# A change to a kernel

A Trainium2 kernel in Tile. Each change is traced through the code before it is run; then its result is given, and at the end why.

## The inputs

From the reference program:

~~~python
D_MODEL = 1024
BATCH = 1
SEQ = 1024
DEPTH = 1
HEAD_DIM = 64
BLK = 128
A_GROUPS = ((128, 1), (512, 4), (2048, 16))
A_HEADS = 4
B_Q_HEADS = 8
B_KV_HEADS = 2
B_WINDOW = 128
C_HEADS = 4
N_BRANCH = 3
NUM_BUCKETS = 32
MAX_DISTANCE = max(w for w, _ in A_GROUPS)
D_FF = 4 * D_MODEL
CONV_WIDTH = 3
EPS = 1e-6
A_WIDTH = A_HEADS * HEAD_DIM
B_WIDTH = B_Q_HEADS * HEAD_DIM
C_WIDTH = C_HEADS * HEAD_DIM
B_GROUP = B_Q_HEADS // B_KV_HEADS
N_A_GROUP_HEADS = len(A_GROUPS) * A_HEADS
N_BIAS_HEADS = N_A_GROUP_HEADS + B_Q_HEADS
A_QKV_COLS = 3 * N_A_GROUP_HEADS * HEAD_DIM
B_Q_COLS = B_WIDTH
B_KV_COLS = 2 * B_KV_HEADS * HEAD_DIM
C_QKV_COLS = 3 * C_WIDTH
GATE_COLS = N_BRANCH * D_MODEL
OFF_B_Q = A_QKV_COLS
OFF_B_KV = OFF_B_Q + B_Q_COLS
OFF_C = OFF_B_KV + B_KV_COLS
OFF_GATE = OFF_C + C_QKV_COLS
IN_COLS = OFF_GATE + GATE_COLS
SCALE = HEAD_DIM ** -0.5
kernel_name = 'hybrid_dilated_swa_stickbreak_convffn'
_drawn_inputs = setup_inputs
def setup_inputs(seed: int = 0) -> dict:
    key = jax.random.key(seed)
    ks = jax.random.split(key, 17)
    def nrm(k, shape, scale):
        return jax.random.normal(k, shape, jnp.float32) * scale
    def gain(k):
        return 1.0 + nrm(k, (DEPTH, D_MODEL), 0.1)
    return {
        'x': nrm(ks[0], (BATCH, SEQ, D_MODEL), 1.0),
        'rel_bias': nrm(ks[1], (NUM_BUCKETS, N_BIAS_HEADS), 0.5),
        'attn_pre_norm': gain(ks[2]),
        'w_in': nrm(ks[3], (DEPTH, D_MODEL, IN_COLS), D_MODEL ** -0.5),
        'b_gate': nrm(ks[4], (DEPTH, N_BRANCH, D_MODEL), 0.1),
        'sinks': nrm(ks[5], (DEPTH, B_Q_HEADS), 0.5),
        'w_br_a': nrm(ks[6], (DEPTH, A_WIDTH, D_MODEL), A_WIDTH ** -0.5),
        'w_br_b': nrm(ks[7], (DEPTH, B_WIDTH, D_MODEL), B_WIDTH ** -0.5),
        'w_br_c': nrm(ks[8], (DEPTH, C_WIDTH, D_MODEL), C_WIDTH ** -0.5),
        'w_out': nrm(ks[9], (DEPTH, D_MODEL, D_MODEL), D_MODEL ** -0.5),
        'attn_post_norm': gain(ks[10]),
        'ffn_pre_norm': gain(ks[11]),
        'w_up': nrm(ks[12], (DEPTH, D_MODEL, 2 * D_FF), D_MODEL ** -0.5),
        'conv_w': nrm(ks[13], (DEPTH, CONV_WIDTH, 2 * D_FF), CONV_WIDTH ** -0.5),
        'conv_b': nrm(ks[14], (DEPTH, 2 * D_FF), 0.02),
        'w_down': nrm(ks[15], (DEPTH, D_FF, D_MODEL), D_FF ** -0.5),
        'ffn_post_norm': gain(ks[16]),
    }
def setup_inputs(seed=0):
    import zlib
    import numpy as np
    out = dict(_drawn_inputs(seed))
    spreads = {}
    factors = {'sinks': 8.0, 'conv_b': 3.48}
    for name, (base, spread) in spreads.items():
        noise = np.random.default_rng([zlib.crc32(name.encode()), seed]).standard_normal(out[name].shape)
        drawn = base * np.exp(spread * noise) if base else spread * noise
        out[name] = __import__('jax').numpy.asarray(drawn.astype(out[name].dtype))
    for name, factor in factors.items():
        out[name] = (out[name] * factor).astype(out[name].dtype)
    return out
~~~

## The kernel

This version passes the check below. Parts that the changes do not touch are left out, as marked.

~~~python
import math
from contextlib import ExitStack
import numpy as np
import concourse.bass as bass
import concourse.tile as tile
from concourse import mybir
from concourse._compat import with_exitstack
F32 = mybir.dt.float32
F32R = mybir.dt.float32r
BF16 = mybir.dt.bfloat16
AF = mybir.ActivationFunctionType
ALU = mybir.AluOpType
PSUM = bass.MemoryType.PSUM
DRAM = bass.MemoryType.DRAM
P = 128
T = 1024
D = 1024
KT = D // P
DFF = 4096
NB = T // P
EPS = 1e-6
SCALE = 0.125
# ... lines 23 to 30 left out
C_NEG, C_L, C_NL, C_ID, C_SEL = 0, 128, 256, 384, 512
NQK = 21
# ... lines 33 to 61 left out
def decoder_kernel(ctx, tc, x, rel_bias, attn_pre, w_in, b_gate, sinks, w_br_a, w_br_b, w_br_c,
# ... lines 63 to 68 left out
    const = ctx.enter_context(tc.tile_pool(name="const", bufs=1))
    mb = ExitStack()
    mbuf = mb.enter_context(tc.tile_pool(name="mbuf", bufs=1))
    scratch = ctx.enter_context(tc.tile_pool(name="scratch", bufs=1, space=DRAM))
# ... lines 73 to 75 left out
    ident = const.tile([P, P], F32, name="ident")
# ... lines 77 to 81 left out
    qk_d = scratch.tile([NQK, 2, P, T], F32, name="qk_d")
    v_d = scratch.tile([9, P, NB, P], F32, name="v_d")
# ... lines 84 to 86 left out
    def dram_bc(v):
        return bass.AP(v.tensor, v.offset, [[0, P], [1, v.shape[-1]]])
    def rstd_of(pool, ss, tag):
        ms = pool.tile([P, 1], F32, tag=tag + "m", name="ms", bufs=4)
        nc.vector.tensor_scalar(ms, ss, 1.0 / D, EPS, op0=ALU.mult, op1=ALU.add)
        rs = pool.tile([P, 1], F32, tag=tag + "r", name="rs", bufs=4)
        nc.gpsimd.tensor_tensor(rs, ms, half[:, 0:1], op=ALU.pow)
        return rs
    def split(hi, lo, src, scale=1.0):
        nc.scalar.activation(hi, src, AF.Copy, scale=scale)
# ... lines 97 to 100 left out
    def sub(o, a, b):
        nc.vector.tensor_tensor(o, a, b, op=ALU.subtract)
    def add(o, a, b):
        nc.vector.tensor_tensor(o, a, b, op=ALU.add)
    PASSES = ((0, 0), (0, 1), (1, 0))
    def mm3_steps(ps, st, mv, nk, start=True, stop=True, **kw):
# ... lines 107 to 113 left out
        for _ in mm3_steps(*args, **kw):
            pass
    def tok(n):
        return slice(512 * n, 512 * n + 512)
# ... lines 118 to 154 left out
    class Strassen:
# ... lines 156 to 158 left out
        def mv(self, name):
# ... lines 160 to 163 left out
        def weights(self):
            if len(self.raw) == len(self.got):
                self.load()
            self.got.append(weights_first(self.raw[len(self.got)]))
        def rest(self, f):
            weights_rest(self.wb, self.w, self.pairs[f][1], self.got[f], f == 0)
        def first(self):
# ... lines 171 to 173 left out
            mm3(a, W["P1"], self.mv("11"), 4)
            mm3(b, W["P2"], self.mv("21"), 4)
            self.begun.append((a, b))
        def products(self, f, ug, uv):
            W, (a, b) = self.got[f], self.begun[f]
            nc.scalar.copy(ug[:, tok(0)], a)
            add(ug[:, tok(0)], ug[:, tok(0)], b)
            mm3(a, W["P6"], self.mv("T2"), 4, **CH)
            nc.scalar.copy(ug[:, tok(1)], a)
            c = self.bank_b("st_c")
            mm3(c, W["P5"], self.mv("T1"), 4)
            nc.scalar.copy(uv[:, tok(1)], c)
            mm3(a, W["P7"], self.mv("T3"), 4, **CH)
            add(uv[:, tok(1)], uv[:, tok(1)], a)
            mm3(c, W["P3"], self.mv("22"), 4, **CH)
            add(ug[:, tok(1)], ug[:, tok(1)], c)
            mm3(a, W["P4"], self.mv("T4"), 4, **CH)
            nc.scalar.copy(uv[:, tok(0)], a)
        def products_begin(self, f, ug, uv):
            W, (a, b) = self.got[f], self.begun[f]
            c, d = self.bank_b("st_c"), self.bank_d("st_d")
            mm3(c, W["P5"], self.mv("T1"), 4)
            mm3(d, W["P3"], self.mv("22"), 4)
            nc.scalar.copy(ug[:, tok(0)], a)
            add(ug[:, tok(0)], ug[:, tok(0)], b)
            mm3(a, W["P6"], self.mv("T2"), 4, **CH)
            nc.scalar.copy(ug[:, tok(1)], a)
            add(ug[:, tok(1)], ug[:, tok(1)], c)
            add(ug[:, tok(1)], ug[:, tok(1)], d)
            nc.scalar.copy(uv[:, tok(1)], c)
            mm3(a, W["P7"], self.mv("T3"), 4, **CH)
            add(uv[:, tok(1)], uv[:, tok(1)], a)
            mm3(a, W["P4"], self.mv("T4"), 4, **CH)
            nc.scalar.copy(uv[:, tok(0)], a)
        def run(self, ubuf, last=None):
            n = len(self.pairs)
            for f in range(n):
# ... lines 211 to 216 left out
                if f + 2 < n:
                    self.weights()
# ... lines 219 to 221 left out
    def operand(S, hbuf, name):
        pool, tag = {"T2": (hbuf, "HA"), "T1": (hbuf, "HB"), "T3": (hbuf, "HC"),
                     "T4": (mbuf, "WP"), "22": (mbuf, "M1")}[name]
        S.B[name] = pool.tile([P, 2, 4, 512], F32R, tag=tag, name="b" + name)
    def operand_build(S, hfs, ks, cols):
        f11, f21 = hfs[0][:, ks, cols], hfs[0][:, slice(4 + ks.start, 4 + ks.stop), cols]
        f12, f22 = hfs[1][:, ks, cols], hfs[1][:, slice(4 + ks.start, 4 + ks.stop), cols]
        def put_b(name, src):
            split(S.B[name][:, 0, ks, cols], S.B[name][:, 1, ks, cols], src)
        def t1():
            nc.gpsimd.tensor_tensor(f11, f12, f11, op=ALU.subtract)
            put_b("T1", f11)
        def t23():
            nc.gpsimd.tensor_tensor(f12, f22, f12, op=ALU.subtract)
            put_b("22", f22)
            sub(f11, f22, f11)
            put_b("T2", f11)
            put_b("T3", f12)
        def t4():
            sub(f21, f21, f11)
            put_b("T4", f21)
        return t1, t23, t4
    p1a = ExitStack()
    hbuf = p1a.enter_context(tc.tile_pool(name="hbuf", bufs=1))
# ... lines 246 to 260 stand in the diff
    pairs = [(QA + 2 * g + p, KA + 2 * g + p) for p in range(2) for g in range(3)]
    pairs += [(QB, QB + 1), (QB + 2, QB + 3), (QC, KC), (QC + 1, KC + 1)]
    pairs += [(VA + 2 * g, VA + 2 * g + 1) for g in range(3)] + [(VC, VC + 1), (KB, VB)]
    pairs += [(GT + 2 * i, GT + 2 * i + 1) for i in range(12)]
    proj = Strassen(w_in, pairs, lambda name: pse.tile([P, 512], F32, tag="e", name=name), bank_z)
    proj.wb = wb
    xts = [(hbuf if n == 0 else mbuf).tile([P, 4, D], F32, tag="HA" if n == 0 else "WP", name=f"x{n}") for n in range(2)]
    xts = [xts[tt // 4][:, tt % 4, :] for tt in range(NB)]
    for tt in range(NB):
# ... lines 270 to 275 left out
    ps = bank_z("ps_g0")
    nc.tensor.transpose(ps[:, :KT], grow, ident[:KT, :KT])
# ... lines 278 to 280 left out
    hfs = [mbuf.tile([P, KT, 512], F32, tag=t, name=f"hf{n}") for n, t in enumerate(("HD", "M0"))]
    def rms(tt):
        ss = wb.tile([P, 1], F32, tag="ss", name="ss", bufs=8)
        nc.scalar.activation(junk[:, tt % 2], xts[tt], AF.Square, accum_out=ss)
        rs = rstd_of(wb, ss, "a")
        nc.vector.tensor_scalar(xts[tt], xts[tt], rs, None, op0=ALU.mult)
    def to_channels(grp, k):
        ps = bank_z("ps_xT")
        for i in range(4):
            nc.tensor.transpose(ps[:, i * P : i * P + P], xts[4 * grp + i][:, k * P : k * P + P], ident)
        nc.scalar.activation(hfs[grp][:, k, :], ps, AF.Copy, scale=g_attn[:, k : k + 1])
    for tt in range(4):
        rms(tt)
    proj.weights()
# ... lines 295 to 301 left out
    proj.weights()
# ... lines 303 to 305 left out
    builds = [operand_build(proj, hfs, slice(k, k + 1), slice(0, 512)) for k in range(4)]
# ... lines 307 to 316 left out
    ubuf = mbuf.tile([P, 2, 2, T], F32, tag="M0", name="ubuf")
# ... lines 318 to 320 left out
    def init_vectors():
        buf = mbuf.tile([P, 4096], F32, tag="HD", name="ibuf")
# ... lines 323 to 338 left out
        for s in range(4):
            h0, nh = 4 * s, (4 if s < 3 else 8)
            ps = bank_z("ps_rv")
# ... lines 342 to 356 left out
    QK = [c for pr in pairs for c in pr if c < GT and not (VA <= c < VA + 6 or c == VB or c >= VC)]
    VS = [c for pr in pairs for c in pr if VA <= c < VA + 6 or c == VB or VC <= c < GT]
    hst = {}
    def keep_qk(c, u, r):
        dil = dil_of(c)
        scale = SCALE if QA <= c < KA or QB <= c < KB or QC <= c < KC else 1.0
        hi, lo = (hst["b"][:, r, part, :] for part in range(2))
# ... lines 364 to 366 left out
        nc.scalar.activation(res(hi.bitcast(F32R)), src, AF.Copy, scale=scale)
        if scale == 1.0:
            nc.vector.tensor_tensor(res(lo.bitcast(F32R)), src, res(hi), op=ALU.subtract)
        else:
            nc.vector.scalar_tensor_tensor(res(lo.bitcast(F32R)), src, scale, res(hi), op0=ALU.mult, op1=ALU.subtract)
        nc.gpsimd.dma_start(qk_d[QK.index(c)].rearrange("a p t -> p a t"), hst["b"][:, r])
    def keep_v(c, u, r):
        dil = dil_of(c)
        if T // dil < P:
            by_r = hst["b"][:, r, 1, :]
            nc.scalar.copy(by_r.rearrange("p (r l) -> p r l", r=dil), by_residue(u, dil))
            u, dil = by_r, 1
        v = hst["b"][:, r, 0, :].rearrange("p (i c) -> p i c", i=NB)
        for n in range(2):
            ps = bank_z("ps_v")
            for i in range(4):
                b = 4 * n + i
                r, l = divmod(b * P, T // dil)
                t0 = dil * l + r
                nc.tensor.transpose(ps[:, i * P : i * P + P], u[:, t0 : t0 + dil * (P - 1) + 1 : dil], ident)
            nc.vector.tensor_copy(v[:, 4 * n : 4 * n + 4, :], ps.rearrange("p (i c) -> p i c", i=4))
        nc.gpsimd.dma_start(v_d[VS.index(c)], v)
    def keep(f, us):
        if f in (0, 14):
            hst["b"] = mbuf.tile([P, 2, 2, T], F32, tag="HD", name="hst")
        for r in range(2):
            c, u = pairs[f][r], us[r]
            if c in QK:
                keep_qk(c, u, r)
            elif c in VS:
                keep_v(c, u, r)
            else:
                i = c - GT
                hst["sig"] = nc.scalar.activation(u, u, AF.Sigmoid, bias=bg[:, i : i + 1])
                nc.gpsimd.dma_start(gate_d[i], u)
        if f == 13:
            init_vectors()
    ph1, pr1 = ExitStack(), ExitStack()
    units_up = []
# ... lines 406 to 412 stand in the diff
        off = rep_d.offset + h0 * P * 384 + (255 if own_only else 127)
        nc.sync.dma_start(b[:, :, :w], bass.AP(rep_d.tensor, off, [[383, P], [P * 384, 2], [1, w]]))
        if own_only:
            nc.vector.memset(b[64:128, :, 0:64], NEG)
        return b
    HR = (slice(0, 64), slice(64, 128))
    own_rows = HR
# ... lines 420 to 432 stand in the diff
    def load_k(pool, u, c, heads=(0, 1)):
        u["k"], u["kl"] = [], pool.tile([P, T], F32R, tag="kl", name="kl")
        for hh in range(2):
            if hh == 0 or heads[0] != heads[1]:
                t = pool.tile([P, T], F32R, tag=f"k{hh}", name=f"k{hh}")
                fill_k(t, c, heads[hh])
            u["k"].append(t)
            load_rows(u["kl"][HR[hh]], qk_d[QK.index(c), 1, HR[heads[hh]]])
    def load_v(pool, u, c):
        u["v"] = pool.tile([P, NB, P], F32, tag="v", name="v")
        nc.sync.dma_start(u["v"], v_d[VS.index(c)])
    def load_A(p, g):
        def go(pool, u):
            if "bias" not in u:
                u["bias"] = bias_pair(4 * g + 2 * p, g == 2)
            load_q(pool, u, QA + 2 * g + p)
            load_k(pool, u, KA + 2 * g + p)
            load_v(pool, u, VA + 2 * g + p)
        return go
    def load_B(p):
        def go(pool, u):
            u["bias"] = bias_pair(12 + 2 * p, False)
            load_q(pool, u, QB + p)
            load_k(pool, u, KB, (p // 2, p // 2))
# ... lines 457 to 481 stand in the diff
    psb.close()
# ... lines 483 to 499 stand in the diff
    nc.vector.tensor_copy(tri, cst[:, : 2 * P].rearrange("p (a b) -> p a b", a=2))
    Lm, NLm = tri[:, 0, :], tri[:, 1, :]
    csel = ap.tile([P, 512], F32, tag="s", name="csel", bufs=3)
    nc.sync.dma_start(csel[:64, : 3 * P], consts[:64, C_SEL : C_SEL + 3 * P])
    sel = units_up[0].tile([64, 3, P], F32R, name="sel")
    nc.vector.tensor_copy(sel, csel[:64, : 3 * P].rearrange("p (a b) -> p a b", a=3))
    zeros = units_up[0].tile([P, 512], BF16, name="zeros")
    nc.vector.memset(zeros, 0.0)
    wT = sm.tile([64, 512], F32R, name="wT", bufs=1)
    nc.vector.tensor_copy(wT, zeros[:64])
    o_hl = {}
    def open_o(br, tag, half=0):
        t = mbuf.tile([P, 2, 2, T], F32R, tag=tag, name="o_hl")
        for k in range(2):
            for n in range(2):
                o_hl[br, 2 * half + k, n] = [t[:, k, part, tok(n)] for part in range(2)]
    def put_o(br, k, n, src):
        split(*o_hl[br, k, n], src)
    def mm_qk(z, hh, st, mv, low, ss, ms):
        q, k, kl, r = *low, HR[hh]
        nc.tensor.matmul(z, st[hh][:, ss], mv[hh][:, ms], start=True, stop=False)
        a, b = (q[hh], kl) if st is q else (kl, q[hh])
# ... lines 522 to 598 stand in the diff
                    i, w = i0 + b, ws[b]
                    mm_qk(z[:, b, :w], hh, q, k, (q, k, kl), slice(i * P, i * P + P), slice((i + 1) * P - w, (i + 1) * P))
                s = ap.tile([P, 2, 2 * P], F32, tag="s", name="s_ab", bufs=3)
                for b in range(2):
                    w = ws[b]
                    boff = 2 * P - w if banded else 0
# ... lines 605 to 613 stand in the diff
            for hh in range(2):
                ps = psd.tile([P, 4, P], F32, tag="d", name="ps_pT")
                slots = [(b, c) for b in range(2) for c in range(ws[b] // P)]
                for n, (b, c) in enumerate(slots):
                    nc.tensor.transpose(ps[:, n, :], prs[hh][:, b, c * P : c * P + P], ident)
                pT = ap.tile([P, 4, P], F32, tag="pT", name="pT")
                nc.vector.tensor_copy(pT[:, : len(slots), :], ps[:, : len(slots), :])
                out_.append(pT)
            return slots, out_
        def values(i0, ws, slots, pTs, o):
            for n, (b, c) in enumerate(slots):
                i, nch = i0 + b, ws[b] // P
                for hh in range(2):
                    nc.tensor.matmul(o[HR[hh], (i % 4) * P : (i % 4) * P + P],
                                     v[:, i - (nch - 1) + c, vcol(hh) : vcol(hh) + 64], pTs[hh][:, n, :],
                                     start=(c == 0), stop=(c == nch - 1))
        live = scores(0)
        yield
        for n in range(4):
            i0 = 2 * n
            nxt = scores(i0 + 2) if n < 3 else None
            yield
# ... lines 636 to 658 stand in the diff
                return
            nr, nl = dil // 2, 512 // dil
            for m in range(2):
                nc.scalar.copy(num[m].rearrange("p (l r) -> p r l", r=dil)[:, n * nr : n * nr + nr, :],
                               o.rearrange("p (r l) -> p r l", r=nr)[:, :, m * nl : m * nl + nl])
# ... lines 664 to 670 stand in the diff
                for r in range(4):
                    nc.gpsimd.dma_start(sd.rearrange("(b a r) s -> r a b s", b=2, r=4)[r],
                                        st[:, 2 * r : 2 * r + 2].rearrange("a b h s -> a b (h s)"))
            else:
                for rr in range(2):
                    nc.gpsimd.dma_start(sd.rearrange("(l i r) s -> r l i s", i=8, r=2)[rr],
# ... lines 677 to 683 stand in the diff
        nc.vector.tensor_tensor(mn, stats[0][:, :, :, 0], stats[1][:, :, :, 0], op=ALU.min)
        nc.vector.tensor_tensor(mn, mn, stats[2][:, :, :, 0], op=ALU.min)
        cg = sm.tile([P, NB, 3, 2], F32, tag="cg", name="cg")
        den = sm.tile([P, NB, 2], F32, tag="den", name="den")
        tmp = sm.tile([P, NB, 2], F32, tag="tmp", name="tmp")
        for g in range(3):
            nc.vector.tensor_tensor(cg[:, :, g, :], mn, stats[g][:, :, :, 0], op=ALU.subtract)
        nc.scalar.activation(cg, cg, AF.Exp)
        for g in range(3):
            d = den if g == 0 else tmp
            nc.vector.tensor_tensor(d, cg[:, :, g, :], stats[g][:, :, :, 1], op=ALU.mult)
            if g > 0:
                nc.vector.tensor_tensor(den, den, tmp, op=ALU.add)
        nc.vector.reciprocal(den, den)
        for g in range(3):
            nc.vector.tensor_tensor(cg[:, :, g, :], cg[:, :, g, :], den, op=ALU.mult)
        yield
        for n in range(2):
            ps = psd.tile([P, 512], F32, tag="d", name="ps_w")
            for i in range(4):
                nc.tensor.transpose(ps[:6, i * P : i * P + P], cg[:, 4 * n + i].rearrange("a g h -> a (g h)"), ident)
            nc.scalar.copy(wT[0:6], ps[:6])
            nc.vector.tensor_tensor(wT[32:38], ps[:6], wT[0:6].bitcast(F32), op=ALU.subtract)
            yield
            ob = ap.tile([P, 512], F32, tag="ob", name="ob", bufs=1)
            for g in range(3):
                pw = psd.tile([P, 512], F32, tag="d", name="pw")
                nc.tensor.matmul(pw, sel[:, g, :], wT, start=True, stop=True)
                if g == 0:
                    nc.vector.tensor_tensor(ob, pw, nums[g][n], op=ALU.mult)
                else:
                    nc.vector.tensor_tensor(nums[g][n], pw, nums[g][n], op=ALU.mult)
                    nc.vector.tensor_tensor(ob, ob, nums[g][n], op=ALU.add)
            put_o(0, p, n, ob)
            yield
    def att_B(p, u):
        kv = p // 2
# ... lines 721 to 744 stand in the diff
    def branch(br, wb, nk, bank, pool, first):
        for d in range(KT):
            raw = wa.tile([P, KT, P], F32, tag="raw", name="wb_raw")[:, :nk]
            nc.sync.dma_start(raw, wb[0][:, d * P : d * P + P].rearrange("(k p) c -> p k c", p=P))
            gates = [pool.tile([P, 512], F32, tag="ab", name="gate", bufs=4) for _ in range(2)]
            for n in range(2):
                nc.sync.dma_start(gates[n], gate_d[br * KT + d, :, tok(n)])
            w = wa.tile([P, 2, 4, P], F32R, tag="hl", name="wb_hl", bufs=4)
            split(w[:, 0, :nk], w[:, 1, :nk], raw)
            for n in range(2):
                pb = bank("ps_b")
                yield from mm3_steps(pb, lambda part, k: w[:, part, k, :],
                                     lambda part, k: o_hl[br, k, n][part], nk)
                dst, gate = merged[n][:, d, :], gates[n]
                if first:
                    nc.vector.tensor_tensor(dst, pb, gate, op=ALU.mult)
                else:
                    nc.vector.tensor_tensor(gate, pb, gate, op=ALU.mult)
# ... lines 763 to 778 stand in the diff
                loads[n + 1](units_up[(n + 1) % 2], states[n + 1])
            side = sides.get(n, iter(()))
            for m, _ in enumerate(atts[n](states[n])):
                if m >= 1:
                    next(side, None)
                yield
# ... lines 785 to 810 stand in the diff
        pass
    ph1.close()
    ps1.close()
    psx.close()
    pr1.close()
    px2 = ExitStack()
    gp = px2.enter_context(tc.tile_pool(name="gp", bufs=4, side="right"))
    pse = ctx.enter_context(tc.tile_pool(name="pse2", bufs=5, space=PSUM))
    def bank_e(name):
        return pse.tile([P, 512], F32, tag="e", name=name)
    hbuf = mb.enter_context(tc.tile_pool(name="hbuf2", bufs=1))
    HT = ("HA", "HB", "HC")
    wo_t = {}
    def load_wo(pool, tag, kp):
        t = pool.tile([P, 2, 2, D], F32R, tag=tag, name=f"wo{kp}")
        for k in range(2):
# ... lines 827 to 831 left out
            yield
        wo_t[kp] = t
    def all_wo():
        for kp in range(1, 4):
            yield from load_wo(hbuf, HT[kp - 1], kp)
    wo = all_wo()
    for n, _ in enumerate(branch(1, w_br_b, 4, bank_d, gp, False)):
        if n % 8 == 7:
            next(wo, None)
    for _ in wo:
        pass
    for _ in load_wo(mbuf, "WP", 0):
        pass
    px2.close()
    b0x = ExitStack()
    b0 = b0x.enter_context(tc.tile_pool(name="b02", bufs=1, side="right"))
# ... lines 848 to 851 left out
    yp = p3.enter_context(tc.tile_pool(name="yp", bufs=2))
    gpost = yp.tile([P, D], F32, name="gpost", bufs=1)
    nc.gpsimd.dma_start(gpost, dram_bc(attn_post))
    gpre = yp.tile([P, D], F32, name="gpre", bufs=1)
    nc.gpsimd.dma_start(gpre, dram_bc(ffn_pre))
    hfs = []
    def out_proj(tt):
        n, i = tt // 4, tt % 4
        cols = slice(i * P, i * P + P)
        m_hl = []
        for kh in range(2):
            t = yp.tile([P, 2, 4, P], F32R, tag="mhl", name="m_hl", bufs=3)
            split(t[:, 0], t[:, 1], merged[n][:, 4 * kh : 4 * kh + 4, cols])
            m_hl.append(t)
        ys = [bank_e("ps_y") for _ in range(2)]
        for c in range(2):
            ks = (2, 3, 4, 5, 6, 7, 0, 1)
            mm3(ys[c], lambda part, k: m_hl[ks[k] // 4][:, part, ks[k] % 4, :],
                lambda part, k: wo_t[ks[k] // 2][:, ks[k] % 2, part, tok(c)], KT)
        return ys
    def residual(tt, ys):
        n, i = tt // 4, tt % 4
        cols = slice(i * P, i * P + P)
        if i == 0:
            hfs.append(mbuf.tile([P, KT, 512], F32, tag="HD" if n == 0 else "M0", name=f"hf{n}"))
# ... lines 877 to 879 left out
        ss = yp.tile([P, 2], F32, tag="ss", name="ss3", bufs=4)
# ... lines 881 to 884 left out
        rs = rstd_of(yp, ss[:, 0:1], "b")
# ... lines 886 to 890 left out
        nc.scalar.activation(y, xt, AF.Square, accum_out=s2)
# ... lines 892 to 914 left out
    for cols in (slice(0, 384), slice(384, 512)):
        for go in operand_build(up, hfs, slice(0, 4), cols):
            go()
        if cols.start == 0:
            p3.close()
            up.wb = wbx.enter_context(tc.tile_pool(name="wb2", bufs=2))
            up.rest(0)
    ubuf = mbuf.tile([P, 2, 2, T], F32, tag="M0", name="ubuf")
    ybuf = mbuf.tile([P, 2, 2, T], F32, tag="HD", name="ybuf")
# ... lines 924 to 936 left out
    def open_p4a():
        b0x.close()
        p4ax.append(ctx.enter_context(tc.tile_pool(name="p4a", bufs=2, side="right")))
# ... lines 940 to 944 left out
    p4 = ctx.enter_context(tc.tile_pool(name="p4", bufs=2))
    NK = NF // 2
# ... lines 947 to 957 left out
    def down_product(banks, make, start, stagger=0):
# ... lines 959 to 966 left out
        for kk in range(0, NK, 2):
# ... lines 968 to 983 left out
        for _ in down_product(*args):
# ... lines 985 to 1012 left out
    def finish(n, m):
        rows = slice((4 * n + m) * P, (4 * n + m + 1) * P)
        parts = [yq[f"{n + 1}{c + 1}"][:, m, :] for c in range(2)]
        ss = p4.tile([P, 2], F32, tag="ss", name="ssf", bufs=4)
# ... lines 1017 to 1024 left out
        rs = rstd_of(p4, ss[:, 0:1], "f")
# ... lines 1026 to 1039 left out
    for n in "st":
        res.append(p4.tile([P, NK, 512], F32, name=n + "_res", bufs=1))
# ... lines 1042 to 1059 left out
        for _ in finish(0, m):
# ... lines 1061 to 1078 left out
def kernel(**inputs):
# ... lines 1080 to 1082 left out
    consts, onehot = shape_constants()
# ... lines 1084 to 1086 left out
    for name, a in feed.items():
        arrays[f"in_{name}_dram"] = a
        args.append(nc.dram_tensor(f"in_{name}_dram", a.shape, mybir.dt.from_np(a.dtype), kind="ExternalInput").ap())
    for i, (shape, dtype) in enumerate(_OUTS):
        args.append(nc.dram_tensor(f"out_{i}_dram", shape, mybir.dt.from_np(np.dtype(dtype)), kind="ExternalOutput").ap())
# ... lines 1092 to 1095 left out
~~~

## The check

Each version is built for the chip and then run in the instruction-level simulator with its race detector on. The run must end, and the outputs must be finite and agree with the reference within bounds. A version can fail by a data race, a semaphore race, a deadlock, NaN or inf, wrong values, a read of memory that it has not written, or a refusal by the build. The simulator fills memory that was never written with NaN and refuses most reads of bytes that still belong to an earlier tile. Tile gives a tile its slot at its first write; tiles of one tag take their slots in the order in which the code first writes them, while other ready work may be reordered; a deadlock over slots is found when the kernel is built.

## Change 1, to the kernel above

~~~diff
--- before.py
+++ after.py
@@ -246,15 +246,13 @@
     b0x = ExitStack()
     b0 = b0x.enter_context(tc.tile_pool(name="b0", bufs=1, side="right"))
     psx = ExitStack()
-    psz = psx.enter_context(tc.tile_pool(name="psz", bufs=1, space=PSUM))
+    psz = psx.enter_context(tc.tile_pool(name="psz", bufs=2, space=PSUM))
     psb = ExitStack()
     pse = psb.enter_context(tc.tile_pool(name="pse", bufs=3, space=PSUM))
     wbx = ExitStack()
     wb = wbx.enter_context(tc.tile_pool(name="wb", bufs=2))
-    zn = [0]
     def bank_z(name):
-        zn[0] += 1
-        return psz.tile([P, 512], F32, tag="zy"[zn[0] % 2], name=name)
+        return psz.tile([P, 512], F32, tag="z", name=name)
     QA, KA, VA = OFF_AQ // P, OFF_AK // P, OFF_AV // P
     QB, KB, VB = OFF_BQ // P, OFF_BK // P, OFF_BV // P
     QC, KC, VC, GT = OFF_CQ // P, OFF_CK // P, OFF_CV // P, OFF_G // P
@@ -406,7 +404,7 @@
     def open_first_unit():
         b0x.close()
         units_up.append(pr1.enter_context(tc.tile_pool(name="ua", bufs=1, side="right")))
-        first_unit["bias"] = bias_pair(0, False)
+        first_unit["bias"] = bias_pair(4, False)
     def bias_pair(h0, own_only):
         w = P if own_only else 2 * P
         b = units_up[0].tile([P, 2, 2 * P], F32, tag="bias", name="bias", bufs=2)
@@ -420,13 +418,13 @@
     other_rows = (HR[1], HR[0])
     def load_rows(dst, src):
         nc.sync.dma_start(dst.bitcast(F32), src)
-    def fill_q(ts, c):
+    def fill_q(ts, c, cols=slice(0, T)):
         for hh in range(2):
             for part, rs in enumerate((own_rows[hh], other_rows[hh])):
-                load_rows(ts[hh][rs], qk_d[QK.index(c), part, HR[hh]])
-    def fill_k(t, c, hh):
+                load_rows(ts[hh][rs, cols], qk_d[QK.index(c), part, HR[hh], cols])
+    def fill_k(t, c, hh, cols=slice(0, T), part=0):
         for rs in HR:
-            load_rows(t[rs], qk_d[QK.index(c), 0, HR[hh]])
+            load_rows(t[rs, cols], qk_d[QK.index(c), part, HR[hh], cols])
     def load_q(pool, u, c):
         u["q"] = [pool.tile([P, T], F32R, tag=f"q{hh}", name=f"q{hh}") for hh in range(2)]
         fill_q(u["q"], c)
@@ -457,25 +455,31 @@
             load_v(pool, u, VB)
         return go
     cu = {}
-    def load_C(p):
+    cu = {}
+    def load_C_qk(p, cols=slice(0, T)):
         if p == 0:
-            cu["qk"] = mbuf.tile([P, 4, T], F32R, tag="M0", name="c_qk")
-            cu["m"] = mbuf.tile([P, 4, T], F32, tag="M1", name="c_m")
-            cu["sp"] = mbuf.tile([P, 2, 2, 2, 512], F32R, tag="HD", name="c_sp")
-            cu["zs"] = cu["m"][:, 2:4].rearrange("p a (b t) -> p a b t", b=2)
-        u = {"q": [cu["qk"][:, hh] for hh in range(2)], "k": [cu["qk"][:, 2 + hh] for hh in range(2)],
-             "kl": ap.tile([P, T], F32R, tag="ckl", name="c_kl", bufs=1), "v": cu["m"][:, 1].rearrange("p (i c) -> p i c", i=NB)}
-        fill_q(u["q"], QC + p)
+            cu["qk"] = mbuf.tile([P, 4, T], F32R, tag="HD", name="c_qk")
+        fill_q([cu["qk"][:, hh] for hh in range(2)], QC + p, cols)
         for hh in range(2):
-            fill_k(u["k"][hh], KC + p, hh)
-            load_rows(u["kl"][HR[hh]], qk_d[QK.index(KC + p), 1, HR[hh]])
-        nc.sync.dma_start(u["v"], v_d[VS.index(VC + p)])
-        return u
+            fill_k(cu["qk"][:, 2 + hh], KC + p, hh, cols)
+    def load_C_rest(p, cols=slice(0, T)):
+        if p == 0:
+            cu["kl"] = mbuf.tile([P, 8, 512], F32R, tag="M0", name="c_kl")
+            cu["v"] = mbuf.tile([P, 8, 512], F32, tag="M1", name="c_v")
+            cu["kl1"] = ap.tile([P, T], F32R, tag="ckl", name="c_kl1", bufs=1)
+        kl = [cu["kl"][:, 6:8].rearrange("p a t -> p (a t)"), cu["kl1"]]
+        for hh in range(2):
+            fill_k(kl[hh], KC + p, hh, cols, 1)
+        bl = slice(cols.start // P, cols.stop // P)
+        v = cu["v"][:, 6:8].rearrange("p a (i c) -> p (a i) c", c=P)
+        nc.sync.dma_start(v[:, bl], v_d[VS.index(VC + p), :, bl])
+        return dict(q=[cu["qk"][:, hh] for hh in range(2)], k=[cu["qk"][:, 2 + hh] for hh in range(2)], kl=kl, v=v)
     proj.post = keep
     first_unit = {}
     def last():
         open_first_unit()
-        load_A(0, 0)(units_up[0], first_unit)
+        load_A(0, 1)(units_up[0], first_unit)
+        load_C_qk(0)
     proj.run(ubuf, last)
     wbx.close()
     p1a.close()
@@ -483,17 +487,22 @@
     with tc.issue_after(hst["sig"].ins):
         nc.scalar.preload_act_table_set("natural_log_exp_and_others")
     ps1 = ExitStack()
-    pst = ps1.enter_context(tc.tile_pool(name="pst", bufs=2, space=PSUM))
     pso = ps1.enter_context(tc.tile_pool(name="pso", bufs=1, space=PSUM))
     ap = ph1.enter_context(tc.tile_pool(name="att", bufs=2))
     sm = ph1.enter_context(tc.tile_pool(name="small", bufs=2))
     units_up.append(ph1.enter_context(tc.tile_pool(name="ub", bufs=1)))
-    nsink = sm.tile([P, 8], F32, name="nsink", bufs=1)
-    psink = sm.tile([P, 8], F32, name="psink", bufs=1)
-    nc.sync.dma_start(psink, dram_bc(sinks))
-    nc.vector.tensor_scalar(nsink, psink, -1.0, None, op0=ALU.mult)
-    negd = units_up[0].tile([P, P], F32, name="negd")
-    nc.sync.dma_start(negd, consts[:, C_NEG : C_NEG + P])
+    sinks_row = sm.tile([P, 8], F32, name="sinks_row", bufs=1)
+    nc.sync.dma_start(sinks_row, dram_bc(sinks))
+    nsink = sm.tile([P, 8, 2], F32, name="nsink", bufs=1)
+    psink = sm.tile([P, 8, 2], F32, name="psink", bufs=1)
+    for b in range(2):
+        nc.vector.tensor_copy(psink[:, :, b], sinks_row)
+        nc.vector.tensor_scalar(nsink[:, :, b], sinks_row, -1.0, None, op0=ALU.mult)
+    negd = units_up[0].tile([P, 2, P], BF16, name="negd")
+    cneg = ap.tile([P, 512], F32, tag="s", name="cneg", bufs=3)
+    nc.sync.dma_start(cneg[:, :P], consts[:, C_NEG : C_NEG + P])
+    nc.vector.tensor_copy(negd[:, 0, :], ident)
+    nc.vector.tensor_copy(negd[:, 1, :], cneg[:, :P])
     cst = ap.tile([P, 512], F32, tag="s", name="cst", bufs=3)
     nc.sync.dma_start(cst[:, : 2 * P], consts[:, C_L : C_L + 2 * P])
     tri = units_up[0].tile([P, 2, P], F32R, name="tri")
@@ -522,77 +531,70 @@
         nc.tensor.matmul(z, a[r, ss], b[r, ms], start=False, stop=True)
     def att_C(p, u):
         q, k, kl, v = u["q"], u["k"], u["kl"], u["v"]
-        steps = [(qh, j) for qh in range(2) for j in range(4 * qh + 3, -1, -1)]
-        banks, live = {}, {}
-        def logits(qh, j):
-            diag = j >= 4 * qh
-            c0 = P * (j - 4 * qh) if diag else 0
-            w = 512 - c0
-            out_ = []
-            par = steps.index((qh, j)) % 2
+        steps = [(c, j) for c in range(4) for j in range(2 * c + 1, -1, -1)]
+        banks = {}
+        def two(t):
+            return t.rearrange("p (h t) -> p h t", h=2)
+        def logits(n):
+            c, j = steps[n]
+            c0 = P if j == 2 * c + 1 else 0
+            z = two(bank_z("z_c"))
             for hh in range(2):
-                z = psz.tile([P, 512], F32, tag="z", name="z_c")
-                mm_qk(z[:, :w], hh, k, q, (q, k, kl), slice(j * P, j * P + P),
-                      slice(512 * qh + c0, 512 * qh + 512))
-                zs = cu["zs"][:, par, hh]
-                d0 = 0
-                if diag:
-                    nc.vector.tensor_tensor(zs[:, :P], z[:, :P], negd, op=ALU.add)
-                    d0 = P
-                if w > d0:
-                    nc.vector.tensor_copy(zs[:, d0:w], z[:, d0:w])
-                ab = ap.tile([P, 512], F32, tag="ab", name="ab", bufs=4)
-                nc.scalar.activation(ab[:, :w], zs[:, :w], AF.Abs)
-                nc.scalar.activation(ab[:, :w], ab[:, :w], AF.Exp, scale=-1.0)
-                nc.scalar.activation(ab[:, :w], ab[:, :w], AF.Ln, bias=1.0)
-                nc.vector.scalar_tensor_tensor(ab[:, :w], zs[:, :w], 0.0, ab[:, :w], op0=ALU.max, op1=ALU.add)
-                parts = [cu["sp"][:, par, hh, n] for n in range(2)]
-                nc.gpsimd.tensor_copy(parts[0][:, :w], ab[:, :w])
-                nc.gpsimd.tensor_tensor(parts[1][:, :w], ab[:, :w], parts[0][:, :w].bitcast(F32), op=ALU.subtract)
-                out_.append((zs, parts))
-            return c0, w, out_
-        def weights(qh, j, c0, w, items):
-            if j == 4 * qh + 3:
-                o = pso.tile([P, 512], F32, tag="o", name="o_c")
-                nc.tensor.matmul(o, zeros[:, :P], zeros, start=True, stop=False)
-                cums = [pst.tile([P, 512], F32, tag="t", name="cum") for _ in range(2)]
-                for cum in cums:
-                    nc.tensor.matmul(cum, zeros[:, :P], zeros, start=True, stop=True)
-                banks[qh] = (o, cums)
-            o, cums = banks[qh]
+                for m, kk in enumerate((k, kl)):
+                    nc.tensor.matmul(z[:, hh, c0:], kk[hh][:, j * P : j * P + P], q[hh][:, 256 * c + c0 : 256 * c + 256],
+                                     start=m == 0, stop=m == 1 and j < 2 * c)
+                if j >= 2 * c:
+                    nc.tensor.matmul(z[:, hh, c0 : c0 + P], negd[:, 0, :], negd[:, 1, :], start=False, stop=True)
+            ab = two(ap.tile([P, 512], F32, tag="ab", name="ab", bufs=4))[:, :, c0:]
+            sp = [two(cu["kl"][:, 2 * (n % 3) + part])[:, :, c0:] for part in range(2)]
+            z, zs = z[:, :, c0:], two(cu["v"][:, n % 3])[:, :, c0:]
+            nc.vector.tensor_copy(zs, z)
+            z = zs
+            nc.scalar.activation(ab, z, AF.Abs)
+            nc.scalar.activation(ab, ab, AF.Exp, scale=-1.0)
+            nc.scalar.activation(ab, ab, AF.Ln, bias=1.0)
+            nc.vector.scalar_tensor_tensor(ab, z, 0.0, ab, op0=ALU.max, op1=ALU.add)
+            nc.scalar.activation(sp[0], ab, AF.Copy)
+            nc.gpsimd.tensor_tensor(sp[1], ab, sp[0].bitcast(F32), op=ALU.subtract)
+            return c, j, c0, z, sp
+        def weights(n, c, j, c0, z, sp):
+            if j == 2 * c + 1:
+                banks["o"] = pso.tile([P, 512], F32, tag="o", name="o_c")
+                nc.tensor.matmul(banks["o"], zeros[:, :P], zeros, start=True, stop=False)
+                banks["cum"] = two(pso.tile([P, 512], F32, tag="cum", name="cum"))
+                nc.tensor.matmul(banks["cum"], zeros[:, :P], zeros, start=True, stop=True)
+            cum, w = banks["cum"][:, :, c0:], z
+            for part in sp:
+                nc.tensor.matmul(cum, Lm, part, start=False, stop=True, skip_group_check=True)
+            sub(w, z, cum)
+            nc.scalar.activation(w, w, AF.Exp)
+            return w
+        def carry(n, c, j, c0, z, sp, w):
+            o, cum = banks["o"], banks["cum"][:, :, c0:]
+            if j > 0:
+                for part in sp:
+                    nc.tensor.matmul(cum, NLm, part, start=False, stop=True, skip_group_check=True)
             for hh in range(2):
-                zs, parts = items[hh]
-                for part in parts:
-                    nc.tensor.matmul(cums[hh][:, c0:], Lm, part[:, :w], start=False, stop=True, skip_group_check=True)
-                nc.vector.tensor_tensor(zs[:, :w], zs[:, :w], cums[hh][:, c0:], op=ALU.subtract)
-                nc.scalar.activation(zs[:, :w], zs[:, :w], AF.Exp)
-        def carry(qh, j, c0, w, items):
-            o, cums = banks[qh]
-            if j > 0:
-                for hh in range(2):
-                    for part in items[hh][1]:
-                        nc.tensor.matmul(cums[hh][:, c0:], NLm, part[:, :w], start=False, stop=True, skip_group_check=True)
-            for hh in range(2):
-                nc.tensor.matmul(o[HR[hh], c0:], v[:, j, HR[hh]], items[hh][0][:, :w], start=False, stop=(j == 0))
+                nc.tensor.matmul(o[HR[hh], c0:256], v[:, j, HR[hh]], w[:, hh], start=False, stop=(j == 0))
             if j == 0:
-                ob = ap.tile([P, 512], F32, tag="oc", name="oc", bufs=4)
-                nc.scalar.copy(ob, o)
-                o_c.append((p, qh, ob))
-        live = logits(*steps[0])
+                if c % 2 == 0:
+                    o_c.append((p, c // 2, ap.tile([P, 512], F32, tag="oc", name="oc", bufs=4)))
+                nc.scalar.copy(o_c[-1][2][:, 256 * (c % 2) : 256 * (c % 2) + 256], o[:, :256])
+        live = logits(0)
         yield
-        for n, st in enumerate(steps):
-            nxt = logits(*steps[n + 1]) if n + 1 < len(steps) else None
+        for n in range(len(steps)):
+            nxt = logits(n + 1) if n + 1 < len(steps) else None
             yield
-            weights(*st, *live)
+            w = weights(n, *live)
             yield
-            carry(*st, *live)
+            carry(n, *live, w)
             live = nxt
     o_c = []
     def att_AB(u, vcol, bias, banded, own, negm, soften, done):
         q, k, kl, v = u["q"], u["k"], u["kl"], u["v"]
         def scores(i0):
             ws = [P if own(i) else 2 * P for i in (i0, i0 + 1)]
-            prs = []
+            ss = []
             for hh in range(2):
                 z = psd.tile([P, 2, 2 * P], F32, tag="d", name="z_ab")
                 for b in range(2):
@@ -605,9 +607,9 @@
                     nc.vector.tensor_tensor_reduce(
                         out=s[:, b, :w], in0=z[:, b, :w], in1=bias[:, hh, boff : boff + w], scale=-1.0,
                         scalar=3.0e38, op0=ALU.add, op1=ALU.min, accum_out=negm(hh, i0 + b))
-                pr = ap.tile([P, 2, 2 * P], F32, tag="e", name="pr", bufs=4)
-                soften(hh, i0, s, pr, ws)
-                prs.append(pr)
+                ss.append(s)
+            prs = [ap.tile([P, 2, 2 * P], F32, tag="e", name="pr", bufs=4) for _ in range(2)]
+            soften(i0, ss, prs, ws)
             return ws, prs
         def transposed(ws, prs):
             out_ = []
@@ -636,23 +638,23 @@
             slots, pTs = transposed(*live)
             yield
             if n % 2 == 0:
-                o = psz.tile([P, 512], F32, tag="y", name="o_ab")
+                o = pso.tile([P, 512], F32, tag="oab", name="o_ab")
             values(i0, live[0], slots, pTs, o)
             if n % 2 == 1:
                 done(n // 2, o)
             live = nxt
-    a_state = {0: ([], []), 1: ([], [])}
+    a_state = {0: ({}, {}), 1: ({}, {})}
     def att_A(p, g, u):
         dil = A_DIL[g]
         stats, nums = a_state[p]
         bias = u["bias"]
         num = [ap.tile([P, 512], F32, tag="x", name="num", bufs=8) for _ in range(2)]
         st = sm.tile([P, NB, 2, 2], F32, tag="st", name="st", bufs=4)
-        def soften(hh, i0, s, pr, ws):
-            for b in range(2):
-                w = ws[b]
-                nc.scalar.activation(pr[:, b, :w], s[:, b, :w], AF.Exp, scale=-1.0,
-                                     bias=st[:, i0 + b, hh, 0:1], accum_out=st[:, i0 + b, hh, 1:2])
+        def soften(i0, ss, prs, ws):
+            for hh in range(2):
+                for b, w in enumerate(ws):
+                    nc.scalar.activation(prs[hh][:, b, :w], ss[hh][:, b, :w], AF.Exp, scale=-1.0,
+                                         bias=st[:, i0 + b, hh, 0:1], accum_out=st[:, i0 + b, hh, 1:2])
         def done(n, o):
             if g == 0:
                 nc.scalar.copy(num[n], o)
@@ -664,7 +666,7 @@
         yield from att_AB(u, lambda hh: 64 * hh, bias, g != 2,
                           lambda i: g == 2 or (g == 1 and i % 2 == 0) or i == 0,
                           lambda hh, i: st[:, i, hh, 0:1], soften, done)
-        nums.append(num)
+        nums[g] = num
         if g > 0:
             sd = scratch.tile([T, 4], F32, name=f"sd{p}{g}")
             if g == 1:
@@ -677,7 +679,7 @@
                                         st[64 * rr : 64 * rr + 64].rearrange("l i h s -> l i (h s)"))
             st = sm.tile([P, NB, 2, 2], F32, tag="stn", name="stn")
             nc.gpsimd.dma_start(st.rearrange("a i h s -> a i (h s)"), sd.rearrange("(i a) s -> a i s", a=P))
-        stats.append(st)
+        stats[g] = st
     def combine(p):
         stats, nums = a_state[p]
         mn = sm.tile([P, NB, 2], F32, tag="mn", name="mn")
@@ -721,24 +723,26 @@
         bias = u["bias"]
         nms = {}
         def negm(hh, i):
-            if i % 2 == 0:
-                nms[hh] = sm.tile([P, 2], F32, tag="nm", name="nm", bufs=4)
-            return nms[hh][:, i % 2 : i % 2 + 1]
-        def soften(hh, i0, s, pr, ws):
-            h, nm = 2 * p + hh, nms[hh]
-            nc.vector.tensor_scalar(nm, nm, nsink[:, h : h + 1], None, op0=ALU.min)
-            es = sm.tile([P, 2], F32, tag="es", name="es", bufs=4)
-            nc.scalar.activation(es, nm, AF.Exp, bias=psink[:, h : h + 1])
-            l = sm.tile([P, 2], F32, tag="l", name="l", bufs=4)
-            for b in range(2):
-                w = ws[b]
-                nc.scalar.activation(pr[:, b, :w], s[:, b, :w], AF.Exp, scale=-1.0,
-                                     bias=nm[:, b : b + 1], accum_out=l[:, b : b + 1])
-            nc.vector.tensor_tensor(l, l, es, op=ALU.add)
+            if hh == 0 and i % 2 == 0:
+                nms["n"] = sm.tile([P, 2, 2], F32, tag="nm", name="nm", bufs=4)
+            return nms["n"][:, hh, i % 2 : i % 2 + 1]
+        def soften(i0, ss, prs, ws):
+            nm, h = nms["n"], slice(2 * p, 2 * p + 2)
+            nc.vector.tensor_tensor(nm, nm, nsink[:, h], op=ALU.min)
+            es = sm.tile([P, 2, 2], F32, tag="es", name="es", bufs=4)
+            add(es, nm, psink[:, h])
+            nc.scalar.activation(es, es, AF.Exp)
+            l = sm.tile([P, 2, 2], F32, tag="l", name="l", bufs=4)
+            for hh in range(2):
+                for b, w in enumerate(ws):
+                    nc.scalar.activation(prs[hh][:, b, :w], ss[hh][:, b, :w], AF.Exp, scale=-1.0,
+                                         bias=nm[:, hh, b : b + 1], accum_out=l[:, hh, b : b + 1])
+            add(l, l, es)
             nc.vector.reciprocal(l, l)
-            for b in range(2):
-                w = ws[b]
-                nc.vector.tensor_scalar(pr[:, b, :w], pr[:, b, :w], l[:, b : b + 1], None, op0=ALU.mult)
+            for hh in range(2):
+                for b, w in enumerate(ws):
+                    pr = prs[hh][:, b, :w]
+                    nc.scalar.activation(pr, pr, AF.Copy, scale=l[:, hh, b : b + 1])
         yield from att_AB(u, lambda hh: 64 * kv, bias, True, lambda i: i == 0,
                           negm, soften, lambda n, o: put_o(1, p, n, o))
     merged = []
@@ -763,16 +767,17 @@
                     nc.gpsimd.tensor_tensor(dst, dst, gate, op=ALU.add)
     def bank_d(name):
         return psd.tile([P, 512], F32, tag="d", name=name)
-    def bank_c(name):
-        return pst.tile([P, 512], F32, tag="t", name=name)
     open_o(0, "WP")
     states = [first_unit] + [{} for _ in range(9)]
-    loads = [load_A(p, g) for p in range(2) for g in range(3)] + [load_B(p) for p in range(4)]
-    atts = [lambda u, p=p, g=g: att_A(p, g, u) for p in range(2) for g in range(3)]
+    loads = [load_A(p, g) for p in range(2) for g in (1, 2, 0)] + [load_B(p) for p in range(4)]
+    atts = [lambda u, p=p, g=g: att_A(p, g, u) for p in range(2) for g in (1, 2, 0)]
     atts += [lambda u, p=p: att_B(p, u) for p in range(4)]
     def stream_C():
-        for p in range(2):
-            yield from att_C(p, load_C(p))
+        yield from att_C(0, load_C_rest(0))
+        for n in range(2):
+            load_C_qk(1, tok(n))
+            u = load_C_rest(1, tok(n))
+        yield from att_C(1, u)
     def stream(units, sides):
         for n in units:
             if n + 1 < len(loads):
@@ -785,26 +790,29 @@
             for _ in side:
                 pass
     sc = stream_C()
-    for _ in stream(range(6), {3: combine(0)}):
-        next(sc, None)
+    next(sc)
+    late = {3: combine(0), 6: combine(1)}
+    for m, _ in enumerate(stream(range(6), late)):
+        for _ in range(2 if m > 1 else 1):
+            next(sc, None)
     for _ in sc:
-        pass
-    for _ in combine(1):
         pass
     merged += [mbuf.tile([P, KT, 512], F32, tag=f"M{n}", name=f"merged{n}") for n in range(2)]
     open_o(1, "HD")
-    for p, qh, ob in o_c:
-        o_hl[2, p, qh] = [ap.tile([P, 512], F32R, tag="x", name="oc_hl", bufs=8) for _ in range(2)]
-        put_o(2, p, qh, ob)
-    fill = branch(0, w_br_a, 2, bank_c, ap, True)
-    for m, _ in enumerate(stream(range(6, 8), {})):
-        for _ in range(2):
+    fill = iter(())
+    for m, _ in enumerate(stream(range(6, 8), late)):
+        if m == 6:
+            for p, qh, ob in o_c:
+                o_hl[2, p, qh] = [ap.tile([P, 512], F32R, tag="x", name="oc_hl", bufs=8) for _ in range(2)]
+                put_o(2, p, qh, ob)
+            fill = branch(0, w_br_a, 2, bank_z, ap, True)
+        for _ in range(3):
             next(fill, None)
     for _ in fill:
         pass
     open_o(1, "WP", 1)
-    fill = branch(2, w_br_c, 2, bank_c, ap, False)
-    for m, _ in enumerate(stream(range(8, 10), {})):
+    fill = branch(2, w_br_c, 2, bank_z, ap, False)
+    for m, _ in enumerate(stream(range(8, 10), late)):
         for _ in range(2):
             next(fill, None)
     for _ in fill:
~~~

### Trace

1. Hunks in order.
- `psz`: bufs 1 to 2; `bank_z` uses the single tag "z" instead of "z"/"y".
- First bias `bias_pair(4, False)`; `fill_q`/`fill_k` gain `cols` and `part`.
- `load_C` split: `c_qk` moves to tag HD, `c_kl` to M0, `c_v` to M1, `c_kl1` on "ckl". `last()` loads unit (0,1) and calls `load_C_qk(0)`.
- `pst` removed; sinks become [P,8,2]; `negd` becomes BF16 [ident | NEG].
- `att_C` rewritten: 20 steps of 256 query columns, both heads in one bank, mask added by matmul, tags "o" and "cum" in `pso`.
- `att_AB`: `soften` once per `i0` for both heads; `o_ab` on `pso` tag "oab"; dicts for stats and nums.
- `att_B`: merged soften, normalisation on ScalarE.
- Driver: group order (1,2,0), `combine(1)` beside unit 6, `oc_hl` made at m == 6, `branch` on `bank_z`.

2. PSUM banks. Before: psz 2, pst 2, pso 1, plus psd. After: psz 2, pso o/cum/oab 3, plus psd. The total is unchanged. The two "z" slots serve the projection's pairs as z/y did, with the same alternation.

3. Tag HD, one slot: hf0, hst (f=0), ibuf (f=13), hst (f=14), then `c_qk`. pairs: 0-5 A qk, 6-9 B/C qk, 10-12 VA, 13 VC, 14 (KB,VB), 15-26 gates. Gate pairs do not touch `hst`, so its last use is f=14 and `c_qk` can take the slot. The call site of `last` is left out. `qk_d` for QC and KC is written at f=8, 9. [P,4,T] is 16 KiB, equal to `hst`. M0 and M1 get [P,8,512], 16 KiB each. `merged` and `open_o(1,"HD")` follow the drain `for _ in sc`.

4. Loads. `part=1` places the lo rows of head hh in both row halves. q[hh] holds hi in its own rows and lo in the others; k[hh] holds hi twice. m=0 gives k_hi·q_hi + k_hi·q_lo, m=1 gives k_lo·q_hi + k_lo·q_lo over 128 rows: the full product. `cu["kl"]` slices 6:8 hold kl[0]; sp uses 2·(n%3)+part = 0..5. `cu["v"]` slices 6:8 give 8 blocks of 128; zs uses 0..2. Disjoint. For p=1, tok(0) gives `bl` 0:4 and tok(1) gives 4:8; all are traced after `att_C(0)` ends, so Tile orders the overwrite.

5. `logits`. c=0: j=1 has c0=128, queries 128:256, mask on 128:256; j=0 has c0=0, mask on 0:128 (key block 0 against query block 0). c=3: j=7, j=6 are masked, j=5..0 are not. Does head 1's `start` harm head 0 in the shared bank? The Trainium skill's page "PSUM — Partial Sum Buffer" states that `first_mm` clears bits, not data, over the bank. Head 0's three matmuls, mask included, sit inside the `hh` loop before head 1's start, and that page has matmuls completing in program order. Head 0's data is final. ident.T @ NEG equals NEG; the value of the C_NEG constants is left out, and BF16 has fp32's exponent range. `negd[:,0]` and `negd[:,1]` are both written before use.

6. `weights`/`carry`. At j=2c+1 zero matmuls write all 512 columns of `o` and `cum`, setting every bit; later `start=False` matmuls add. `cum` and `part` are both [P,2,256−c0] views, at most 512 elements, one bank; whether the builder accepts the [P,2,256] output against the flat `zeros` is not shown. With c0=128 only columns 128: of each half are written in z, zs, sp and read back. `sub(w, z, cum)` has one PSUM input. Slots n%3: `logits(n+1)` writes (n+1)%3 before `carry(n)` reads n%3. `o[HR[hh], c0:256]` is [64,256−c0], matching `w[:, hh]`. At j==0, c even opens `oc`, c odd fills 256:512; four tiles for bufs=4. "o" and "cum" with one slot each: the earlier tile's readers are traced before the next zeroing.

7. Tag "s", bufs 3. `cneg`, `cst`, `csel` take three slots and are freed by their copies. `scores` now holds two `s` until `soften`; z of hh=0 is freed by its reduce, so psd is not held. Tag "e", bufs 4: live pair plus next pair. That closes.

8. `att_B`. `negm` allocates at hh=0, even i, once per `scores`; all four entries are written before `soften`. `nsink[:, h]` is [P,2,2] indexed (head, b), as is `nm`. es = exp(nm + sink), as before. `AF.Copy` with a pointer scale on SBUF fp32 is a per-partition multiply, a legal ScalarE operand. `l` is fully written by four accumulator outputs.

9. Group order. Unit 0 is (0,1): bias 4g+2p = 4, own_only False, matching `bias_pair(4, False)`. Units 0-2 fill keys 1,2,0 for p=0, so `combine(0)` at unit 3 finds all three; `combine(1)` at unit 6 likewise. Tag "st" bufs 4: stats kept are st(0,0) and "stn" tiles, bufs 2. Unit 3 is now (1,1) and allocates a third `stn` at its end. `combine(0)` reads `stats` before its first yield, at m=1 of unit 3, so both slots free.

10. Tag "x", bufs 8. Units 0-2: 6 nums. Unit 3: 2 more, 8 in all. `att_AB` yields 9 times per unit; `combine` yields 5 times, and its last `nums` reads are traced at m=5 of unit 3. Units 4, 5 allocate 4 after the p=0 six are released: 6 live. Within one unit the first writes go num[0] then num[1] for both done forms.

11. `oc_hl` at outer m == 6 of unit 6. The outer m follows the inner one, and `next(side)` runs before the yield. side calls at m=1..5 give yields 1 to 5; yield 5 follows `put_o(0,1,1,ob)`. At m=6 `combine(1)` is exhausted. All six nums have their readers traced, so the eight `oc_hl` get slots, and `o_hl[0,1,n]` is written before `branch(0)` reads it. None of those readers waits on `oc_hl`.

12. WP. The `open_o(0)` tile is read by `branch(0)`, drained before `open_o(1,"WP",1)`. `branch` gates share "ab" (bufs 4) only after `sc` drains; bank "z" too. `next(sc)` runs `load_C_rest(0)` after `ap` exists. `wT` is rewritten by combine(1) under Tile's ordering.

13. SBUF. Growth: sinks tiles about 128 bytes; `negd` stays 512 bytes. The pool totals cannot be formed. `c_qk` written inside `last()` needs no new space. `nc.scalar.activation(sp[0], ab, AF.Copy)` writes F32R as `split` does, and GpSimd subtracts in SBUF only, full partitions, ordered by Tile.

14. Weighing. No printed line gives a race, stale read, slot cycle or wrong index. The riskiest new access is the shared z bank with two groups, closed by the mask matmul lying inside the `hh` loop; next is the "x" tag, closed by `if m == 6`. What remains is builder acceptance of strided PSUM outputs and of a BF16 matmul over part of an F32R group, which the Trainium skill does not say. A pass is forecast.

Verdict before the run: it passes the check (chance of passing: 70 in 100).

### Result

The version passed the check.

## Why change 1 passed

A near version failed with a data race:

~~~text
PsumBankConflict: PSUM bank conflict (core 0): PE WRITE(z_c_4071) and the earlier PE WRITE(z_c_4071) both use PSUM bank 4, partitions 0-31, and nothing orders them: the earlier instruction is PE instruction #2438 and engine PE is only synchronized with PE instructions through #2437. PSUM collision: two Tensor Engine matmuls from different row tiles (stationary operands at SBUF partitions 0 and 64, tiling mode 64x128) write the same PSUM bank quadrant (partitions 0-127 and 0-127) without ordering. The PE array runs different row tiles of one tiling mode concurrently; on trn2 this is NRT error 1004 (PSUM_COLLISION) at 4 or more fp32 columns per matmul and silently wrong sums at 1-2 columns.
[cut]
~~~

From that version to this one (the hunks that bear on the fault; one other is left out):

~~~diff
--- before.py
+++ after.py
@@ -423,7 +423,7 @@
             for part, rs in enumerate((own_rows[hh], other_rows[hh])):
                 load_rows(ts[hh][rs, cols], qk_d[QK.index(c), part, HR[hh], cols])
-    def fill_k(t, c, hh, cols=slice(0, T)):
+    def fill_k(t, c, hh, cols=slice(0, T), part=0):
         for rs in HR:
-            load_rows(t[rs, cols], qk_d[QK.index(c), 0, HR[hh], cols])
+            load_rows(t[rs, cols], qk_d[QK.index(c), part, HR[hh], cols])
     def load_q(pool, u, c):
         u["q"] = [pool.tile([P, T], F32R, tag=f"q{hh}", name=f"q{hh}") for hh in range(2)]
@@ -467,7 +467,8 @@
             cu["kl"] = mbuf.tile([P, 8, 512], F32R, tag="M0", name="c_kl")
             cu["v"] = mbuf.tile([P, 8, 512], F32, tag="M1", name="c_v")
-        kl = cu["kl"][:, 6:8].rearrange("p a t -> p (a t)")
+            cu["kl1"] = ap.tile([P, T], F32R, tag="ckl", name="c_kl1", bufs=1)
+        kl = [cu["kl"][:, 6:8].rearrange("p a t -> p (a t)"), cu["kl1"]]
         for hh in range(2):
-            load_rows(kl[HR[hh], cols], qk_d[QK.index(KC + p), 1, HR[hh], cols])
+            fill_k(kl[hh], KC + p, hh, cols, 1)
         bl = slice(cols.start // P, cols.stop // P)
         v = cu["v"][:, 6:8].rearrange("p a (i c) -> p (a i) c", c=P)
@@ -540,6 +541,7 @@
             z = two(bank_z("z_c"))
             for hh in range(2):
-                mm_qk(z[:, hh, c0:], hh, k, q, (q, k, kl), slice(j * P, j * P + P),
-                      slice(256 * c + c0, 256 * c + 256), j < 2 * c)
+                for m, kk in enumerate((k, kl)):
+                    nc.tensor.matmul(z[:, hh, c0:], kk[hh][:, j * P : j * P + P], q[hh][:, 256 * c + c0 : 256 * c + 256],
+                                     start=m == 0, stop=m == 1 and j < 2 * c)
                 if j >= 2 * c:
                     nc.tensor.matmul(z[:, hh, c0 : c0 + P], negd[:, 0, :], negd[:, 1, :], start=False, stop=True)
~~~

The weakest place is `z = two(bank_z("z_c"))`, where both heads of `att_C` write partitions 0-127 of one PSUM bank. The Trainium skill's page "PSUM — Partial Sum Buffer" states the rule: different row tiles of one tiling mode may not write the same bank quadrant at once, and software must order them. The message agrees.

The near version called `mm_qk` here, with one argument more than the printed definition takes. The second matmul of that definition, `nc.tensor.matmul(z, a[r, ss], b[r, ms], ...)` with `r = HR[hh]`, takes 64 rows from partition 0 for head 0 and from partition 64 for head 1. These match the message's "partitions 0 and 64, tiling mode 64x128" on `z_c_4071`, bank 4. Queue order did not separate them.

This version contracts over all 128 partitions in both terms: `kk[hh][:, j * P : j * P + P]` against `q[hh][:, ...]`. No row tile remains in that bank. `fill_k(kl[hh], KC + p, hh, cols, 1)` makes this correct by placing a head's low part in both row halves, with `c_kl1` as the second head's tile. The two matmuls sum to (k_hi + k_lo)·(q_hi + q_lo).

The printed `mm_qk` is also called in the original `att_C` and in `att_AB`. There each head takes its own `z` tile inside `for hh in range(2)`. A chip run of this version: not run.

The trace in hindsight. The forecast was right, on an incomplete cause. Steps 5 and 14 named the shared z bank but closed only the written-bits risk; program order does not stop row tiles from overlapping. Step 4 holds the deciding fact, "over 128 rows", but used it for the arithmetic alone.

Step 13 is false in "sinks tiles about 128 bytes": 32 + 64 + 64 = 160 against 64 before, a growth of 96.

Steps 2, 3 and 5 rested on left-out lines: the projection's use of the z slots, the call site of `last`, the C_NEG values. The pass settles the builder doubts of steps 6 and 14 and the SBUF total, for build and simulator only.

To carry over. When a change packs two heads into one PSUM bank on the same partitions, check the start partition and row count of each matmul's operands. Two 64-row matmuls of one tiling mode from partitions 0 and 64 that write the same bank quadrant need separate banks or quadrants, explicit ordering, or a rewrite that takes them off different row tiles or out of one tiling mode, such as one over all 128 rows.
